# A change to a kernel

A Trainium2 kernel in raw Bass. Each change is traced through the code before it is run; then its result is given, and at the end why.

## The inputs

From the reference program:

~~~python
D_MODEL = 1024
BATCH = 1
SEQ = 512
DEPTH = 4
N_MIXERS = 3
N_A_LAYERS = (DEPTH + 2) // 3
N_B_LAYERS = (DEPTH + 1) // 3
N_C_LAYERS = DEPTH // 3
NORM_EPS = 1e-6
NEG_BIG = -1e30
LB_FLOOR = 1e-30
A_WIDTH = D_MODEL
A_HEAD_DIM = 128
A_HEADS = A_WIDTH // A_HEAD_DIM
A_CHUNK = 64
B_HEAD_DIM = 64
B_HEADS = D_MODEL // B_HEAD_DIM
B_WIDTH = B_HEADS * B_HEAD_DIM
DILATED_GROUPS = ((128, 1), (512, 4), (2048, 16))
B_N_GROUPS = len(DILATED_GROUPS)
ALIBI_MAX_EXP = 8.0
C_WIDTH = D_MODEL
C_CHUNK = 128
C_GROUPS = 8
C_GROUP_DIM = C_WIDTH // C_GROUPS
kernel_name = 'hybrid_hgrn2_dilated_gmlp'
_drawn_inputs = setup_inputs
def setup_inputs(seed: int = 0) -> dict:
    key = jax.random.key(seed)
    ks = jax.random.split(key, 16)
    nrm = jax.random.normal
    f32 = jnp.float32
    return {
        'x': nrm(ks[0], (BATCH, SEQ, D_MODEL), f32),
        'norm_w': 1.0 + 0.02 * nrm(ks[1], (DEPTH, D_MODEL), f32),
        'a_w_in': nrm(ks[2], (N_A_LAYERS, D_MODEL, 4 * A_WIDTH), f32) * D_MODEL ** -0.5,
        'a_lower_bounds': 0.1 * nrm(ks[3], (N_A_LAYERS, A_WIDTH), f32),
        'a_o_norm_w': 1.0 + 0.02 * nrm(ks[4], (N_A_LAYERS, A_HEAD_DIM), f32),
        'a_w_out': nrm(ks[5], (N_A_LAYERS, A_WIDTH, D_MODEL), f32) * A_WIDTH ** -0.5,
        'b_w_in': nrm(ks[6], (N_B_LAYERS, D_MODEL, (3 * B_N_GROUPS + 1) * B_WIDTH), f32) * D_MODEL ** -0.5,
        'b_q_norm_w': 1.0 + 0.02 * nrm(ks[7], (N_B_LAYERS, B_N_GROUPS, B_HEAD_DIM), f32),
        'b_k_norm_w': 1.0 + 0.02 * nrm(ks[8], (N_B_LAYERS, B_N_GROUPS, B_HEAD_DIM), f32),
        'b_w_out': nrm(ks[9], (N_B_LAYERS, B_WIDTH, D_MODEL), f32) * B_WIDTH ** -0.5,
        'c_w_in': nrm(ks[10], (N_C_LAYERS, D_MODEL, 3 * C_WIDTH), f32) * D_MODEL ** -0.5,
        'c_v_norm_w': 1.0 + 0.02 * nrm(ks[11], (N_C_LAYERS, C_WIDTH), f32),
        'c_v_norm_b': 0.02 * nrm(ks[12], (N_C_LAYERS, C_WIDTH), f32),
        'c_w_s': nrm(ks[13], (N_C_LAYERS, C_GROUPS, C_CHUNK, C_CHUNK), f32) * C_CHUNK ** -0.5,
        'c_b_s': 1.0 + 0.1 * nrm(ks[14], (N_C_LAYERS, C_GROUPS, C_CHUNK), f32),
        'c_w_out': nrm(ks[15], (N_C_LAYERS, C_WIDTH, D_MODEL), f32) * C_WIDTH ** -0.5,
    }
def setup_inputs(seed=0):
    import zlib
    import numpy as np
    out = dict(_drawn_inputs(seed))
    spreads = {}
    factors = {'a_lower_bounds': 8.0,
     'a_o_norm_w': 3.845,
     'b_q_norm_w': 8.0,
     'b_k_norm_w': 8.0,
     'c_v_norm_w': 8.0,
     'c_v_norm_b': 8.0}
    for name, (base, spread) in spreads.items():
        noise = np.random.default_rng([zlib.crc32(name.encode()), seed]).standard_normal(out[name].shape)
        drawn = base * np.exp(spread * noise) if base else spread * noise
        out[name] = __import__('jax').numpy.asarray(drawn.astype(out[name].dtype))
    for name, factor in factors.items():
        out[name] = (out[name] * factor).astype(out[name].dtype)
    return out
~~~

## The kernel

This version passes the check below. Parts that the changes do not touch are left out, as marked.

~~~python
from contextlib import ExitStack
import numpy as np
import concourse.bass as bass
from concourse import mybir
F32 = mybir.dt.float32
F32R = mybir.dt.float32r
U8 = mybir.dt.uint8
ALU = mybir.AluOpType
ACT = mybir.ActivationFunctionType
AX = mybir.AxisListType.X
P = 128
D = 1024
S = 512
# ... lines 14 to 34 left out
WINDOW = 32
# ... lines 36 to 47 left out
B_BANKS = B_UNITS + 2
V0_BANK, GATE_BANK = 4, 9
UNIT_BANK = (0, 1, 2, 3, 5, 6, 7, 8)
# ... lines 51 to 57 stand in the diff
ACC_OF = (HEADS * A_CHUNKS, HEADS * B_BANKS, 4 * TT + C_UG_CHUNKS, HEADS * A_CHUNKS)
ACC0 = [sum(ACC_OF[:n]) for n in range(4)]
def a_ring(par, c):
# ... lines 61 to 70 left out
    last = C_V_CHUNKS + C_UG_CHUNKS - 2
# ... lines 72 to 80 left out
    at = 3 * WINDOW // 2
# ... lines 82 to 87 left out
    before = np.where(j >= i, j - i - P, MASKED)
# ... lines 89 to 97 left out
def build(nc, x, norm_w, a_w_in, a_lower_bounds, a_o_norm_w, a_w_out, b_w_in, b_q_norm_w, b_k_norm_w,
# ... lines 99 to 105 left out
    with ctx:
# ... lines 107 to 136 left out
        at = 0
        a_qq, at = carve(at, 6, S)
        a_qq = a_qq.rearrange("p (h x) s -> p h x s", h=2)
        a_q, a_far, a_farthest = a_qq[:, :, 0], a_qq[:, :, 1], a_qq[:, :, 2]
        a_k, at = carve(at, 2, S)
        a_t, at = carve(at, 2, 2 * S)
        a_v, at = carve(at, 2, S)
        a_gate, at = carve(at, 2, S)
        a_sig, at = carve(at, 3, S)
        a_vt, at = carve(at, TT, P)
        a_sd, at = carve(at, TT, P)
        a_kt, at = carve(at, 3, P)
        a_st, at = carve(at, 3, P)
        a_sq, at = carve(at, TT, P)
        a_on, at = carve(at, TT, P)
        a_ss, at = carve(at, 3, TT)
        a_qk, at = carve(at, S + S // 2)
        a_sw, at = carve(at, TT, WINDOW)
        a_ones, at = carve(at, WINDOW)
        a_mask = sb("a_mask", [P, MASKS], U8)
        at = 0
        b_qk, at = carve(at, 6, S)
        b_v0, at = carve(at, TT, P)
        b_sg, at = carve(at, S)
        b_w, at = carve(at, S)
        b_t, at = carve(at, S)
        b_s0, at = carve(at, 2, 2, 256)
# ... lines 164 to 169 stand in the diff
        b_g, at = carve(at, 2, S)
        b_sq, at = carve(at, S)
        b_dist, at = carve(at, 4 * P)
        b_lse, at = carve(at, 2, S)
        b_d = b_lse[:, 0]
        b_ss, at = carve(at, 3 * TT * 4)
        b_rs, at = carve(at, 3 * TT * 4)
        b_m, at = carve(at, 4 * B_SLOTS)
        b_l, at = carve(at, 4 * B_SLOTS)
        b_rl, at = carve(at, 4 * B_SLOTS)
        b_lnl, at = carve(at, 4 * B_SLOTS)
        slope = sb("slope", [P, 48])
        at = 0
        c_v, at = carve(at, TT, D)
        c_base, at = carve(at, HEADS, P)
        c_ones, at = carve(at, P)
        c_ws, at = carve(at, HEADS, P)
        c_wt, at = carve(at, HEADS, P)
        c_bs, at = carve(at, HEADS, P)
        c_sp, at = carve(at, S)
        c_x2, at = carve(at, 2, S)
        c_z, at = carve(at, 2, S)
        c_u, at = carve(at, 2, S)
        c_g, at = carve(at, 2, S)
        c_st, at = carve(at, TT, 12)
        c_mv, at = carve(at, TT, 4)
        causal, at = carve(at, P)
        ps = [ctx.enter_context(nc.psum_tensor(f"ps{n}", [P, S], F32)) for n in (0, 1)]
        scores2 = ctx.enter_context(nc.psum_tensor("scores2", [P, 2 * S], F32))
        ps += [scores2[:, 0:S], scores2[:, S:2 * S]]
        ps += [ctx.enter_context(nc.psum_tensor(f"ps{n}", [P, S], F32)) for n in range(4, 8)]
        acc = ps[0:2]
        score = ps[2:4]
# ... lines 203 to 208 stand in the diff
        s_dist = sem("s_dist")
        s_x = [sem(f"s_x{t}") for t in range(TT)]
        s_normw = sem("s_normw")
# ... lines 212 to 279 left out
        s_biased = sem("s_biased")
# ... lines 281 to 283 left out
        pT_act = sem("pT_act")
        pT_dve = sem("pT_dve")
        bo_ready = sem("bo_ready")
# ... lines 287 to 294 left out
        t_copied = sem("t_copied")
        sg_done = sem("sg_done")
        bg_done = sem("bg_done")
        mg_sub = sem("mg_sub")
# ... lines 299 to 350 left out
        def h_banks(n, t):
            if t == 1:
                return score
# ... lines 354 to 356 left out
        def keys_from(u):
            return P if u == 0 else 0
        def slot_half(bank, k):
            return bank[:, k * 2 * P:(k + 1) * 2 * P]
# ... lines 361 to 469 left out
        def _(pe):
# ... lines 471 to 538 left out
            def lead_in(n):
# ... lines 540 to 557 left out
                if n == 0:
                    pe.wait_ge(h_lo, 6)
                    pe.wait_ge(s_const, 16 * SMALL_CONSTANTS)
                    nc.tensor.transpose(spare[:, 0:40], vec_rows[:], ident[0:40, 0:40]).then_inc(s_vecT, 1)
# ... lines 562 to 586 left out
            def layer_a(n, idx):
                H0 = HEADS * idx
                def body(j, par, proj, mix, end):
# ... lines 590 to 592 left out
                    later = not static(h) or h > H0
# ... lines 594 to 601 left out
                    def own_and_pairs():
# ... lines 603 to 605 left out
                        for at, wide in ((0, S), (S, S // 2)):
                            products = a_qk[:, at:at + wide].rearrange("p (t w c) -> p w t c", t=TT, w=WINDOWS)
                            for w in range(WINDOWS):
                                to = score[0][w * WINDOW:(w + 1) * WINDOW, at // 4:(at + wide) // 4]
# ... lines 610 to 612 left out
                    def quad_scores(r):
# ... lines 614 to 621 left out
                        for t in range(TT):
                            for w in range(WINDOWS if m < WINDOW else WINDOWS - 1):
                                rows = slice(w * WINDOW, (w + 1) * WINDOW)
                                keys = slice(t * P + w * WINDOW, t * P + (w + 1) * WINDOW)
                                if m < WINDOW:
                                    of = a_qq[:, prev, 0:2, keys].rearrange("p x (h c) -> p x h c", c=4 * m)[:, :, :, m:]
                                    to = bank[rows, t * 48:t * 48 + 48]
                                else:
                                    of = a_qq[:, prev, 0:3 - w, keys.start + m:keys.stop + m]
                                    to = bank[rows, t * 96:t * 96 + (3 - w) * m]
# ... lines 632 to 642 left out
                    def states():
# ... lines 644 to 646 left out
                        for t in range(TT - 1):
                            last = nc.tensor.matmul(score[0][:, t * P:(t + 1) * P], a_kt[:, t], a_vt[:, t],
                                                    start=True, stop=True)
                        last.then_inc(kv_ready, 1)
                    def values():
                        pe.wait_ge(sd_spread, h * SPREAD + SPREAD)
                        pe.wait_ge(st_step, h * 3 + 3)
                        if later:
                            pe.wait_ge(on_done, h)
                        for t in range(TT):
                            to = obank[:, t * P:(t + 1) * P]
                            last = nc.tensor.matmul(to, a_sd[:, t], a_vt[:, t], start=True, stop=(t == 0))
                            if t:
                                last = nc.tensor.matmul(to, a_q[:, prev, t * P:(t + 1) * P], a_st[:, t - 1],
                                                        start=False, stop=True)
                        last.then_inc(o_ready, 1)
                    def turn_o():
# ... lines 664 to 666 left out
                        for t in range(TT):
                            last = nc.tensor.transpose(turn[1][:, t * P:(t + 1) * P], a_on[:, t], ident[:])
                        last.then_inc(oT_ready, 1)
                    def bank_free(c):
                        first = static(i) and i == 0
                        if c == 0 and not first:
                            pe.wait_ge(v_act, i + H0)
                        if c == 1 and not first:
# ... lines 675 to 711 left out
                    if mix and not proj:
# ... lines 713 to 732 left out
                        values()
# ... lines 734 to 738 left out
                    steps = {}
                    if mix:
                        steps[1] = [turn_v]
                        for r, at in ((0, 4), (1, 11), (2, 17)):
                            steps[at] = [lambda r=r: quad_scores(r)]
                        steps[4].insert(0, own_and_pairs)
                        steps[21] = [turn_k]
                        steps[23] = [states]
                        steps[27] = [values]
                    if last_proj:
                        for k in range(3):
                            steps[24 + k] = [lambda k=k: gate_bank(k)]
                    if end:
                        steps.setdefault(3, []).append(turn_o)
                    if end and not mix:
                        for k in (KT - 3, KT - 2):
                            steps[3].append(lambda k=k: wide(n, k, (2, 3)))
                    for ks in range(len(A_PARTS) * KT):
# ... lines 757 to 768 left out
                        for step in steps.get(ks, ()):
                            step()
                iterations(body)
            def layer_b(n):
                def body(j, par, proj, mix, end):
# ... lines 774 to 776 left out
                    later = not static(h) or h > 0
                    def turn_qk(b, h=h, later=later):
# ... lines 779 to 785 left out
                        elif later:
                            pe.wait_ge((w_copied, w_diff)[b], h)
                        for t in range(TT):
                            of = b_raw[:, g * 4 + t, part * P:(part + 1) * P] if b < 6 else b_vf[:, t * P:(t + 1) * P]
                            last = nc.tensor.transpose(turn[b % 2][:, t * P:(t + 1) * P], of, ident[:])
                        last.then_inc(qkT_ready, 1)
                    def scores(w):
# ... lines 793 to 800 stand in the diff
                            tile = slice(t * P, (t + 1) * P)
                            for g in (1, 2) if stream else (0,):
                                for e in range(2):
                                    head = slice(e * 64, e * 64 + 64)
                                    if stream:
# ... lines 806 to 817 stand in the diff
                            else:
                                pe.wait_ge((pT_act, pT_dve)[e], h * B_SLOTS + w)
                            for at in range(keys_from(w), 4 * P, P):
                                k, key = divmod(at, 2 * P)
                                last = nc.tensor.transpose(turn[e][:, at:at + P], b_s[w % 2][:, k, e, key:key + P], ident[:])
                            last.then_inc(pT_ready, 1)
                    def values(w):
# ... lines 825 to 833 stand in the diff
                            t = 2 * (w % 2) + k
                            v = b_v[:, prev, c * TT + t] if stream else b_v0[:, t - 1 + c]
# ... lines 836 to 842 stand in the diff
                        pe.wait_ge(lse_done, h + 1)
                        pe.wait_ge(pT_act, h * B_SLOTS + B_SLOTS)
                        pe.wait_ge(pT_dve, h * B_SLOTS + B_SLOTS)
                        for stream in range(2):
                            for t in range(TT):
                                tile = slice(t * P, (t + 1) * P)
                                last = nc.tensor.transpose(turn[stream][:, tile], b_lse[:, stream, tile], ident[:])
                            last.then_inc(lseT_ready, 1)
                    def bank_free(v):
                        first = static(i) and i == 0
                        if v == 1 and not first:
# ... lines 854 to 856 left out
                        elif v >= 2 or v == 0 and not first:
# ... lines 858 to 860 left out
                    def first_half(*ks):
                        for k in ks:
                            if k == 0:
                                pe.wait_ge(vf_done, h + 1)
                                pe.wait_ge(bgate_done, h + 1)
                            wide(n, k, (0, 1))
                    def second_half(*ks):
                        pe.wait_ge(s_biased, h * B_SLOTS + B_SLOTS)
                        for k in ks:
# ... lines 870 to 880 stand in the diff
                        first_half(3)
                        turn_p(0)
# ... lines 883 to 900 stand in the diff
                    steps = {}
# ... lines 902 to 915 stand in the diff
                        steps[77] = [lambda: turn_qk(1, i, True)]
                    begin = 0
# ... lines 918 to 921 left out
                    for ks in range(begin, B_BANKS * KT):
# ... lines 923 to 945 left out
                        for step in steps.get(ks, ()):
                            step()
                iterations(body)
            def layer_c(n):
                def turn_weights():
                    pe.wait_ge(cw_masked, 1)
                    pe.wait_ge(h_lo, 8 * n + 8)
                    for g in range(HEADS):
                        last = nc.tensor.transpose(turn[g // 4][:, g % 4 * P:(g % 4 + 1) * P], c_ws[:, g], ident[:])
                    last.then_inc(cwT_ready, 1)
                def weight_sums():
                    pe.wait_ge(cwT_done, 1)
                    pe.wait_ge(c_ones_done, 1)
                    for half in range(2):
                        last = nc.tensor.matmul(turn[half][:], c_ones, c_wt[:, half * 4:half * 4 + 4],
# ... lines 961 to 1009 left out
        def _(act):
            def split_hi(slot, landed_at, ring, n):
                act.wait_ge(raw_landed[slot], landed_at)
                nc.scalar.activation(w_hi[:, ring], raw[:, slot], ACT.Copy).then_inc(hi_done, 1)
# ... lines 1014 to 1028 left out
            def square(n, t):
# ... lines 1030 to 1038 left out
                nc.scalar.activation(stat[:, 4 + t:5 + t], stat[:, t:t + 1], ACT.Sqrt, scale=1.0 / D,
                                     bias=eps[:]).then_inc(root_done, 1)
            def first_norm():
# ... lines 1042 to 1046 left out
                for half in range(2):
                    if half == 0:
                        act.wait_ge(nrow_spread, 2)
                    nc.scalar.activation(norm_b[:, half * S:(half + 1) * S], (obank, spare)[half][:],
                                         ACT.Copy).then_inc(nrow_copied, 1)
# ... lines 1052 to 1074 left out
            def set_hi(t):
# ... lines 1076 to 1078 left out
                nc.scalar.activation(spread(op_hi, t), gathered(e_hi, t), ACT.Copy).then_inc(op_hi_set, 1)
            def h_hi_part(n, t, half):
                act.wait_ge(xT_done, 8 * n + 2 * t + half + 1)
                nc.scalar.activation(h_part(hi_bufs, n, t, half), turned_part(n, t, half),
                                     ACT.Copy).then_inc(h_hi, 1)
# ... lines 1084 to 1086 left out
            def split_y(n, k):
                act.wait_ge(y_done, KT * n + k + 1)
                nc.scalar.activation(op_hi[:, k], y[:, k], ACT.Copy).then_inc(y_hi, 1)
# ... lines 1090 to 1094 left out
            def layer_a(n, idx):
                H0, A0, per = HEADS * idx, ACC0[n], len(A_PARTS)
                def body(j, par, proj, mix, end):
                    i = j * 2 + par
                    h = i + (H0 - 1)
                    later = not static(h) or h > H0
# ... lines 1101 to 1111 left out
                    if mix:
                        act.wait_ge(vT_ready, h + 1)
                        if later:
                            act.wait_ge(o_ready, h)
                        nc.scalar.activation(a_vt, turn[0][:].rearrange("p (t c) -> p t c", t=TT),
                                             ACT.Copy).then_inc(vT_done, 1)
                    def root(of):
# ... lines 1119 to 1121 left out
                        nc.scalar.activation(a_ss[:, 1], a_ss[:, 0], ACT.Sqrt, scale=1.0 / P,
                                             bias=eps[:]).then_inc(oroot_done, 1)
                    def spread_windows():
                        act.wait_ge(sd_done, h * KEPT + KEPT)
                        if later:
                            act.wait_ge(o_ready, h)
                        for w in range(WINDOWS):
                            of = slice(w * WINDOW, (w + 1) * WINDOW)
                            last = nc.scalar.activation(a_sd[of, :, of], a_sw[of], ACT.Copy)
                        last.then_inc(sd_spread, 1)
                    def keep_blocks():
                        act.wait_ge(g_ready, h * G_STEPS + G_STEPS)
                        for w in range(WINDOWS - 1):
                            keys = slice(w * WINDOW, (w + 1) * WINDOW)
                            of = score[1][keys, 0:384].rearrange("p (t c) -> p t c", t=TT)[:, :, 0:(3 - w) * WINDOW]
                            last = nc.scalar.activation(a_sd[keys, :, keys.stop:], of, ACT.Copy)
# ... lines 1138 to 1176 left out
                    if mix:
                        act.wait_ge(kT_ready, h + 1)
                        if later:
                            act.wait_ge(kv_ready, h)
                        nc.scalar.activation(a_kt, spare[:, 0:3 * P].rearrange("p (t c) -> p t c", t=3),
                                             ACT.Copy).then_inc(kT_done, 1)
# ... lines 1183 to 1188 left out
                    if proj:
# ... lines 1190 to 1192 left out
                        nc.scalar.activation(a_v[:, par], acc[0][:], ACT.Copy).then_inc(v_act, 1)
                    if last_proj:
                        split_out(n, (3,))
                    if mix:
# ... lines 1197 to 1199 left out
                        nc.scalar.activation(a_sq, obank[:].rearrange("p (t c) -> p t c", t=TT),
# ... lines 1201 to 1204 left out
            def layer_b(n):
                B0, per = ACC0[n], len(B_PARTS)
                def body(j, par, proj, mix, end):
                    i = j * 2 + par
                    h = i - 1
                    later = not static(h) or h > 0
                    prev = 1 - par
                    def qk_out(b, h=h, later=later):
# ... lines 1213 to 1218 stand in the diff
                        if g < 2 and static(h) and h == 0:
                            of, to = by_tile(turn[b % 2]), (tile_token, tile_residue)[g](to)
                        elif g == 0:
                            of, to = by_residue(turn[b % 2]), by_token(to)
                        nc.scalar.activation(to, of, ACT.Copy, scale=vec[:, col:col + 1]).then_inc(qkT_done, 1)
                    def v_out():
                        act.wait_ge(qkT_ready, h * B_TURNS + B_TURNS)
                        if later:
                            act.wait_ge(bo_ready, h * B_SLOTS - 2)
                        nc.scalar.activation(b_v0, turn[0][:].rearrange("p (t c) -> p t c", t=TT),
                                             ACT.Copy).then_inc(qkT_done, 1)
                    def exps(w, units):
                        act.wait_ge(m_done, h * B_SLOTS + (w + 1))
                        if later:
                            act.wait_ge(l_done, h * B_SLOTS + (w + 1 - B_SLOTS))
                        for k in units:
                            u = 2 * w + k
                            for e in range(2):
                                p = b_s[w % 2][:, k, e, keys_from(u):]
                                nc.scalar.activation(p, p, ACT.Exp, bias=b_m[:, 2 * u + e:2 * u + e + 1],
# ... lines 1239 to 1248 stand in the diff
                            act.wait_ge(lse_done, h)
                        nc.scalar.activation(b_lnl, b_l, ACT.Ln).then_inc(lnl_done, 1)
                    def weight_copy():
                        act.wait_ge(lseT_ready, h * 2 + 1)
                        if later:
                            act.wait_ge(mg_mul, h)
                        nc.scalar.activation(b_w, turn[0][:], ACT.Copy).then_inc(w_copied, 1)
# ... lines 1256 to 1258 left out
                    def dilated_out():
                        act.wait_ge(bo_ready, h * B_SLOTS + B_SLOTS)
                        if later:
                            act.wait_ge(mg_add, h)
                        nc.scalar.activation(by_token(b_t), by_residue(spare), ACT.Copy).then_inc(t_copied, 1)
                    def gate_sigmoid():
                        act.wait_ge(bgate_done, h + 1)
                        if later:
                            act.wait_ge(y_done, h + KT * n)
                        nc.scalar.activation(b_sg, b_g[:, prev], ACT.Sigmoid).then_inc(sg_done, 1)
                    def unit(u):
# ... lines 1270 to 1275 left out
                        else:
                            nc.scalar.activation(b_sq[:, 0:256], bank[:, 0:256], ACT.Square)
                            if u == TT and not (static(i) and i < 2):
                                act.wait_ge(bo_ready, i * B_SLOTS - B_SLOTS)
                            to = b_v[:, par].rearrange("p (g t) c -> p g t c", g=2)[:, :, u - TT]
                            last = nc.scalar.activation(to, bank[:, 256:512].rearrange("p (g c) -> p g c", g=2), ACT.Copy)
                        last.then_inc(u_act, 1)
                    def group0_v():
# ... lines 1284 to 1286 left out
                        nc.scalar.activation(by_token(b_vf), by_residue(acc[0]), ACT.Copy).then_inc(vf_done, 1)
                    def gate():
# ... lines 1289 to 1291 left out
                        nc.scalar.activation(by_token(b_g[:, par]), by_residue(acc[1]), ACT.Copy).then_inc(bgate_done, 1)
                    def roots(units=B_UNITS, of=slice(0, 3 * TT * 4)):
# ... lines 1294 to 1296 left out
                        nc.scalar.activation(b_rs[:, of], b_ss[:, of], ACT.Sqrt, scale=1.0 / 64,
                                             bias=eps[:]).then_inc(broot_done, 1)
# ... lines 1299 to 1305 left out
                    if mix and not proj:
# ... lines 1307 to 1310 left out
                        exps(0, both)
# ... lines 1312 to 1314 left out
                        exps(1, both)
                        p_out(0)
                        freed_y(5)
                        split_out(n, (4,))
                        p_out(1)
                        exps(2, both)
                        freed_y(6)
                        p_out(2)
                        exps(3, both)
                        split_out(n, (5,))
                        log_sums()
                        p_out(3)
# ... lines 1327 to 1360 left out
                        else:
                            plan.append((73.7, roots))
                    if mix:
# ... lines 1364 to 1371 stand in the diff
                        plan.append((46.5, gate_sigmoid))
                        plan.append((60, weight))
                    if static(i) and i == HEADS - 1:
# ... lines 1375 to 1381 left out
            def layer_c(n):
                C0 = ACC0[n]
                def weights_out():
                    act.wait_ge(cwT_ready, 1)
                    for half in range(2):
                        last = nc.scalar.activation(c_wt[:, half * 4:half * 4 + 4],
                                                    turn[half][:].rearrange("p (g c) -> p g c", g=4), ACT.Copy)
# ... lines 1389 to 1396 left out
                for p in range(LAYER_IN[n] // 2):
# ... lines 1398 to 1416 left out
                    if p == 4:
                        for t in range(TT):
                            act.wait_ge(cms_done, t + 1)
                            nc.scalar.activation(c_mv[:, t, 2:3], c_mv[:, t, 1:2], ACT.Sqrt,
                                                 bias=eps[:]).then_inc(croot_done, 1)
# ... lines 1422 to 1448 left out
        def _(dve):
# ... lines 1450 to 1459 left out
            def scale(n, t):
# ... lines 1461 to 1467 left out
                for half in range(2):
# ... lines 1469 to 1471 left out
                    weight = (obank, spare)[half][:] if n == 0 and t < 2 else norm_b[:, cols]
# ... lines 1473 to 1530 left out
            def bounds():
                steps = [0]
                def step(ins):
                    steps[0] += 1
                    ins.then_inc(bound_step, 1)
                    dve.wait_ge(bound_step, steps[0])
                dve.wait_ge(s_vecT, 1)
                nc.vector.tensor_copy(vec[:], spare[:, 0:40]).then_inc(vec_step, 1)
# ... lines 1539 to 1556 left out
            def layer_a(n, idx):
# ... lines 1558 to 1562 left out
                def body(j, par, proj, mix, end):
# ... lines 1564 to 1566 left out
                    later = not static(h) or h > H0
# ... lines 1568 to 1612 left out
                    def far_queries(r):
# ... lines 1614 to 1620 left out
                        to = slice(2, 4) if m < WINDOW else slice(1, 3)
# ... lines 1622 to 1624 left out
                    def farthest_queries(r):
# ... lines 1626 to 1631 left out
                        to, of = far[:, :, 1], far[:, :, 3]
                        if m == WINDOW:
                            to, of = a_farthest[:, prev].rearrange("p (b u m) -> p b u m", u=4, m=m)[:, :, 1], far[:, :, 2]
# ... lines 1635 to 1644 left out
                    def keep_pairs():
                        to = a_sw.rearrange("p t (b u) -> p t b u", u=2)[:, :, :, 1]
                        mask = a_mask[:, WINDOW:3 * WINDOW // 2].unsqueeze(1).to_broadcast([P, TT, WINDOW // 2])
                        of = score[0][:, P:3 * P // 2].rearrange("p (t b) -> p t b", t=TT)
                        nc.vector.copy_predicated(to, mask, of).then_inc(sd_done, 1)
                    def keep_quad(r, back):
                        m = QUADS[r]
                        nb = WINDOW // (4 * m)
                        to = a_sw.rearrange("p t (b c) -> p t b c", c=4 * m)[:, :, :, back * m:]
# ... lines 1654 to 1660 left out
                    def carry():
# ... lines 1662 to 1664 left out
                        nc.vector.tensor_copy(a_st[:, 0], score[0][:, 0:P]).then_inc(st_step, 1)
# ... lines 1666 to 1795 left out
            def layer_b(n):
                B0 = ACC0[n]
                dve.wait_ge(s_dist, 16)
                def body(j, par, proj, mix, end):
# ... lines 1800 to 1802 left out
                    later = not static(h) or h > 0
                    def unit(u):
# ... lines 1805 to 1816 left out
                        if u < TT:
                            to = b_ss[:, 0:32].rearrange("p (g t c) -> p g t c", g=2, t=TT)[:, :, t]
                            nc.vector.tensor_reduce(to, b_sq.rearrange("p (g c d) -> p g c d", g=2, c=4),
# ... lines 1820 to 1833 left out
                    def bias(w):
                        stream = w // 2
                        to_s = b_s[w % 2]
                        if w > 1 or later:
                            dve.wait_ge(pT_ready, h * 8 + 2 * (w - 1))
                        for e in range(2):
                            dve.wait_ge(s_ready, h * 8 + (2 * w + e + 1))
                            for g in (1, 2) if stream else (0,):
# ... lines 1842 to 1848 stand in the diff
                                    last = nc.vector.scalar_tensor_tensor(to_s[:, 1, e], dist, ratio, of[:, 1],
                                                                          ALU.mult, ALU.add)
                                else:
                                    dist = dist.unsqueeze(1).to_broadcast([P, 2, dist.shape[1]])
                                    last = nc.vector.scalar_tensor_tensor(to_s[:, :, e, to], dist, ratio, of[:, :, to],
                                                                          ALU.mult, ALU.add)
                        last.then_inc(s_biased, 1)
                    def peak(w):
                        of = b_s[w % 2]
                        dve.wait_ge(s_biased, h * B_SLOTS + (w + 1))
                        if w == 0:
                            nc.vector.tensor_reduce(b_m[:, 0:2], of[:, 0, :, P:], AX, ALU.max, negate=True)
                            last = nc.vector.tensor_reduce(b_m[:, 2:4], of[:, 1], AX, ALU.max, negate=True)
                        else:
                            last = nc.vector.tensor_reduce(b_m[:, 4 * w:4 * w + 4], of.rearrange("p k e c -> p (k e) c"),
                                                           AX, ALU.max, negate=True)
                        last.then_inc(m_done, 1)
                    def normalise(w):
                        of, p = slice(4 * w, 4 * w + 4), b_s[w % 2]
                        dve.wait_ge(e_done, h * 16 + (4 * w + 4))
                        nc.vector.reciprocal(b_rl[:, of], b_l[:, of]).then_inc(l_done, 1)
                        dve.wait_ge(l_done, h * B_SLOTS + (w + 1))
                        if w == 0:
                            nc.vector.tensor_tensor(p[:, 0, :, P:], p[:, 0, :, P:],
                                                    b_rl[:, 0:2].unsqueeze(2).to_broadcast([P, 2, P]), ALU.mult)
                            last = nc.vector.tensor_tensor(p[:, 1], p[:, 1],
                                                           b_rl[:, 2:4].unsqueeze(2).to_broadcast([P, 2, 2 * P]), ALU.mult)
                        else:
                            p = p.rearrange("p k e c -> p (k e) c")
                            last = nc.vector.tensor_tensor(p, p, b_rl[:, of].unsqueeze(2).to_broadcast([P, 4, 2 * P]),
                                                           ALU.mult)
# ... lines 1880 to 1889 stand in the diff
                        if later:
                            dve.wait_ge(lseT_ready, h * 2)
                        nc.vector.tensor_tensor(b_lse.rearrange("p s (c d) -> p (s c) d", d=64),
# ... lines 1893 to 1895 left out
                    def weight_difference():
                        dve.wait_ge(lseT_ready, h * 2 + 2)
                        dve.wait_ge(w_copied, h + 1)
                        nc.vector.tensor_tensor(by_token(b_w), by_residue(turn[1]), by_token(b_w),
                                                ALU.subtract).then_inc(w_diff, 1)
                    def merge_subtract():
                        dve.wait_ge(bo_ready, h * B_SLOTS + 2)
                        dve.wait_ge(t_copied, h + 1)
                        nc.vector.tensor_tensor(b_d, obank[:], b_t, ALU.subtract).then_inc(mg_sub, 1)
# ... lines 1905 to 1907 left out
                    def into_y():
                        dve.wait_ge(mg_sub, h + 1)
# ... lines 1910 to 1916 left out
                    if mix and not proj:
                        bias(0)
                        peak(0)
                        split_y(n, 3)
                        bias(1)
                        normalise(0)
                        peak(1)
                        split_y(n, 4)
                        p_out(0)
                        normalise(1)
                        bias(2)
                        peak(2)
                        split_y(n, 5)
                        p_out(1)
                        bias(3)
                        normalise(2)
                        peak(3)
                        p_out(2)
                        split_y(n, 6)
                        split_lo_out(n, 4)
                        normalise(3)
                        log_weights()
                        p_out(3)
# ... lines 1940 to 1946 left out
                    if proj:
# ... lines 1948 to 1962 left out
                        else:
                            plan.append((74.5, invert))
                            plan.append((74.6, norm_qk))
                            nj = j if par == 0 else j + 1
                            for c, at in after:
# ... lines 1968 to 1977 stand in the diff
                        plan.append((47.5, gate))
                        plan.append((64, into_y))
# ... lines 1980 to 1985 left out
            def layer_c(n):
# ... lines 1987 to 1990 left out
                def bases():
                    dve.wait_ge(c_sums_ready, 1)
                    for g in range(HEADS):
                        last = nc.vector.scalar_tensor_tensor(c_base[:, g], turn[g // 4][:, g % 4 * P:(g % 4 + 1) * P],
                                                              vec[:, 32 + g:33 + g], c_bs[:, g], ALU.mult, ALU.add)
                    last.then_inc(c_base_done, 1)
                def gelu(u, bank, width, to, meanwhile=()):
# ... lines 1998 to 2008 left out
                    nc.vector.tensor_tensor(to, z, bank, ALU.mult).then_inc(gelu_done, 1)
# ... lines 2010 to 2114 left out
~~~

## The check

Each version is built for the chip and then run in the instruction-level simulator with its race detector on. The run must end, and the outputs must be finite and agree with the reference within bounds. A version can fail by a data race, a semaphore race, a deadlock, NaN or inf, wrong values, a read of memory that it has not written, or a refusal by the build. The simulator fills memory that was never written with NaN and refuses most reads of bytes that still belong to an earlier tile.

## Change 1, to the kernel above

~~~diff
--- before.py
+++ after.py
@@ -51,7 +51,12 @@
 B_TURNS = 7
 QK_TURNS = (0, 1, 2, 3, 5, 6, 7)
 B_SLOTS = 4
-SLOT_AT = (4, 15, 26, 38, 50, 62)
+SCORES_AT = (4, 28)
+BIAS_AT = (4.5, 14.5, 28.5, 33.5)
+EXPS_AT = (8.5, 18.5, 32.5, 38.5)
+NORMAL_AT = (10.4, 22.1, 36.1, 44.1)
+TURN_AT = (15, 25, 39, 49)
+VALUES_AT = (28, 53)
 LAYER_IN = (HEADS * A_CHUNKS, HEADS * B_CHUNKS, C_V_CHUNKS + C_UG_CHUNKS, HEADS * A_CHUNKS)
 IN0 = [sum(LAYER_IN[:n]) + OUT_CHUNKS * n for n in range(4)]
 OUT0 = [IN0[n] + LAYER_IN[n] for n in range(4)]
@@ -164,6 +169,7 @@
         b_s1, at = carve(at, 2, 2, 256)
         b_s = (b_s0, b_s1)
         b_pt, at = carve(at, 2, S)
+        b_p = (b_pt, b_qk[:, 0:2], b_pt, b_qk[:, 0:2])
         b_raw, at = carve(at, 3 * TT, 256)
         b_v, at = carve(at, 2, 2 * TT, P)
         b_vf, at = carve(at, S)
@@ -203,6 +209,7 @@
         turn = ps[4:6]
         obank = ps[6]
         spare = ps[7]
+        slot_banks = (score, (obank, spare), score, turn)
         s_ident = sem("s_ident")
         s_const = sem("s_const")
         s_mask = sem("s_mask")
@@ -793,8 +800,16 @@
                         stream = w // 2
                         if w % 2 == 0:
                             pe.wait_ge(qkT_done, h * B_TURNS + (6 if stream else 2))
-                        if w or later:
-                            pe.wait_ge(s_biased, h * B_SLOTS + w)
+                        if w == 0 and later:
+                            pe.wait_ge(s_biased, h * B_SLOTS - 1)
+                        if w == 1 and later:
+                            pe.wait_ge(mg_sub, h)
+                            pe.wait_ge(t_copied, h)
+                        if w == 2:
+                            pe.wait_ge(s_biased, h * B_SLOTS + 1)
+                        if w == 3:
+                            pe.wait_ge(pT_act, h * B_SLOTS + 2)
+                            pe.wait_ge(pT_dve, h * B_SLOTS + 2)
                         for k in range(2):
                             u = 2 * w + k
                             t = u % TT
@@ -806,12 +821,14 @@
                                         to, keys = slice((g - 1) * P, g * P), tile
                                     else:
                                         to, keys = slice(keys_from(u), 2 * P), slice(max(t - 1, 0) * P, (t + 1) * P)
-                                    last = nc.tensor.matmul(slot_half(score[e], k)[:, to], b_qk[head, 2 * g, tile],
+                                    last = nc.tensor.matmul(slot_half(slot_banks[w][e], k)[:, to], b_qk[head, 2 * g, tile],
                                                             b_qk[head, 2 * g + 1, keys], start=True, stop=True)
                                     if k == 1 and g != 1:
                                         last.then_inc(s_ready, 1)
                     def turn_p(w):
                         pe.wait_ge(p_done, h * B_SLOTS + (w + 1))
+                        if w == 2:
+                            pe.wait_ge(s_biased, h * B_SLOTS + B_SLOTS)
                         for e in range(2):
                             if w == 0:
                                 pe.wait_ge(qkT_done, h * B_TURNS + B_TURNS)
@@ -825,9 +842,8 @@
                         stream = w // 2
                         pe.wait_ge(pT_act, h * B_SLOTS + (w + 1))
                         pe.wait_ge(pT_dve, h * B_SLOTS + (w + 1))
-                        if w % 2 == 0 and later:
-                            pe.wait_ge((mg_sub, t_copied)[stream], h)
                         if w == 0:
+                            pe.wait_ge(s_biased, h * B_SLOTS + 2)
                             pe.wait_ge(qkT_done, h * B_TURNS + B_TURNS)
                         for at in range(keys_from(w), 4 * P, P):
                             k, c = divmod(at // P, 2)
@@ -836,7 +852,7 @@
                             for e in range(2):
                                 head = slice(e * 64, e * 64 + 64)
                                 last = nc.tensor.matmul((obank, spare)[stream][head, t * P:(t + 1) * P], v[:, head],
-                                                        b_pt[:, e, at:at + P], start=(c == 0 or at == keys_from(w)),
+                                                        b_p[w][:, e, at:at + P], start=(c == 0 or at == keys_from(w)),
                                                         stop=(c == 1))
                         last.then_inc(bo_ready, 1)
                     def turn_lse():
@@ -870,11 +886,11 @@
                             wide(n, k, (2, 3))
                     if mix and not proj:
                         scores(0)
+                        scores(1)
                         turn_qk(2)
                         turn_qk(3)
                         first_half(0)
                         turn_qk(4)
-                        scores(1)
                         turn_qk(5)
                         first_half(1, 2)
                         turn_qk(6)
@@ -883,18 +899,18 @@
                         scores(2)
                         first_half(4)
                         turn_p(1)
+                        first_half(5)
+                        scores(3)
                         values(0)
-                        scores(3)
-                        first_half(5)
                         values(1)
+                        first_half(6)
                         turn_p(2)
                         second_half(0)
-                        values(2)
-                        first_half(6)
                         second_half(1)
                         turn_p(3)
                         second_half(2, 3)
                         turn_lse()
+                        values(2)
                         values(3)
                         second_half(4, 5, 6)
                         return
@@ -902,14 +918,11 @@
                     if mix:
                         for b in range(B_TURNS):
                             steps.setdefault(QK_TURNS[b], []).append(lambda b=b: turn_qk(b))
-                        for s in range(B_SLOTS + 2):
-                            at = steps.setdefault(SLOT_AT[s], [])
-                            if s < B_SLOTS:
-                                at.append(lambda w=s: scores(w))
-                            if s >= 2:
-                                at.append(lambda w=s - 2: values(w))
-                            if 1 <= s <= B_SLOTS:
-                                at.append(lambda w=s - 1: turn_p(w))
+                        for w in range(B_SLOTS):
+                            steps.setdefault(SCORES_AT[w // 2], []).append(lambda w=w: scores(w))
+                        for w in range(B_SLOTS):
+                            steps.setdefault(VALUES_AT[w // 2], []).append(lambda w=w: values(w))
+                            steps.setdefault(TURN_AT[w], []).append(lambda w=w: turn_p(w))
                         steps[57] = [turn_lse]
                     if static(i) and i == HEADS - 1:
                         steps[74] = [lambda: turn_qk(0, i, True)]
@@ -1213,6 +1226,8 @@
                         act.wait_ge(qkT_ready, h * B_TURNS + (b + 1))
                         if later:
                             act.wait_ge(s_ready, h * 8)
+                            if b < 2:
+                                act.wait_ge(bo_ready, h * B_SLOTS)
                         g, part = divmod(b, 2)
                         col = 18 + 3 * part + g
                         of, to = turn[b % 2][:], b_qk[:, b]
@@ -1239,10 +1254,10 @@
                                                      accum_out=b_l[:, 2 * u + e:2 * u + e + 1]).then_inc(e_done, 1)
                     def p_out(w):
                         act.wait_ge(pT_ready, h * 8 + (2 * w + 1))
-                        if w or later:
-                            act.wait_ge(bo_ready, h * B_SLOTS + w)
+                        if w > 1 or w == 0 and later:
+                            act.wait_ge(bo_ready, h * B_SLOTS + w - 1)
                         first = keys_from(w)
-                        nc.scalar.activation(b_pt[:, 0, first:], turn[0][:, first:], ACT.Copy).then_inc(pT_act, 1)
+                        nc.scalar.activation(b_p[w][:, 0, first:], turn[0][:, first:], ACT.Copy).then_inc(pT_act, 1)
                     def log_sums():
                         act.wait_ge(e_done, h * 16 + 16)
                         if later:
@@ -1364,8 +1379,8 @@
                         for b in range(B_TURNS):
                             plan.append((QK_TURNS[b] + 1, v_out if b == 6 else lambda b=b: qk_out(b)))
                         for w in range(B_SLOTS):
-                            plan.append((SLOT_AT[w] + 4.5, lambda w=w: exps(w, (0, 1))))
-                            plan.append((SLOT_AT[w + 1] + 0.8, lambda w=w: p_out(w)))
+                            plan.append((EXPS_AT[w], lambda w=w: exps(w, (0, 1))))
+                            plan.append((TURN_AT[w] + 0.8, lambda w=w: p_out(w)))
                         plan.append((46, log_sums))
                         plan.append((58, weight_copy))
                         plan.append((63, dilated_out))
@@ -1842,7 +1857,7 @@
                                 to = slice((g - 1) * P, g * P) if stream else slice(0, 2 * P)
                                 dist = b_dist[:, 2 * P * stream:][:, to]
                                 ratio = slope[:, bass.ds(h * 2 + (16 * g + e), 1)]
-                                of = score[e][:].rearrange("p (k c) -> p k c", k=2)
+                                of = slot_banks[w][e][:].rearrange("p (k c) -> p k c", k=2)
                                 if w == 0:
                                     nc.vector.scalar_tensor_tensor(to_s[:, 0, e, P:], dist[:, P:], ratio, of[:, 0, P:],
                                                                    ALU.mult, ALU.add)
@@ -1880,10 +1895,10 @@
                         last.then_inc(p_done, 1)
                     def p_out(w):
                         dve.wait_ge(pT_ready, h * 8 + (2 * w + 2))
-                        if w or later:
-                            dve.wait_ge(bo_ready, h * B_SLOTS + w)
+                        if w > 1 or w == 0 and later:
+                            dve.wait_ge(bo_ready, h * B_SLOTS + w - 1)
                         first = keys_from(w)
-                        nc.vector.tensor_copy(b_pt[:, 1, first:], turn[1][:, first:]).then_inc(pT_dve, 1)
+                        nc.vector.tensor_copy(b_p[w][:, 1, first:], turn[1][:, first:]).then_inc(pT_dve, 1)
                     def log_weights():
                         dve.wait_ge(lnl_done, h + 1)
                         dve.wait_ge(m_done, h * B_SLOTS + B_SLOTS)
@@ -1968,10 +1983,10 @@
                                 plan.append((at, lambda c=c: split_lo_chunk(IN0[n], len(B_PARTS), nj, 1 - par, c, b_ring)))
                     if mix:
                         for w in range(B_SLOTS):
-                            plan.append((SLOT_AT[w] + 0.5, lambda w=w: bias(w)))
-                            plan.append((SLOT_AT[w] + 0.6, lambda w=w: peak(w)))
-                            plan.append((SLOT_AT[w] + (6.4 if w == 0 else 8), lambda w=w: normalise(w)))
-                            plan.append((SLOT_AT[w + 1] + 0.9, lambda w=w: p_out(w)))
+                            plan.append((BIAS_AT[w], lambda w=w: bias(w)))
+                            plan.append((BIAS_AT[w] + 0.1, lambda w=w: peak(w)))
+                            plan.append((NORMAL_AT[w], lambda w=w: normalise(w)))
+                            plan.append((TURN_AT[w] + 0.9, lambda w=w: p_out(w)))
                         plan.append((46.2, log_weights))
                         plan.append((59, weight_difference))
                         plan.append((63.5, merge_subtract))
~~~

### Trace

1. The hunks in order.
- Constants: `SLOT_AT` is replaced by `SCORES_AT`, `BIAS_AT`, `EXPS_AT`, `NORMAL_AT`, `TURN_AT` and `VALUES_AT`.
- `b_p`: slots 1 and 3 take `b_qk[:, 0:2]`; slots 0 and 2 keep `b_pt`.
- `slot_banks`: scores go to ps2/3, ps6/7, ps2/3 and ps4/5.
- PE `scores`: new waits on `s_biased`, `mg_sub`, `t_copied`, `pT_act` and `pT_dve`; new target banks.
- PE `turn_p(2)`: new wait on `s_biased`.
- PE `values`: the waits on `mg_sub`/`t_copied` go, `s_biased` comes, and the operand is `b_p[w]`.
- PE tail (`if mix and not proj`): `scores(1)`, `scores(3)`, `first_half(5)`, `first_half(6)` and `values(2)` move.
- PE steps: new step numbers.
- ACT: `qk_out` waits on `bo_ready` for b < 2; `p_out` has a new count and target; plan times change.
- DVE: `bias` reads `slot_banks`; `p_out` changes as on ACT; plan times change. The tail lists of ACT and DVE do not change.

2. Do the score banks stay safe? `scores(0)` of head h waits `s_biased >= 4h-1`, so biases 0, 1 and 2 of head h-1 are done, and bias(2) is the last reader of ps2/3. `scores(2)` waits 4h+1, so bias(0) is done. For h=3 the counts are 11 and 13. Closed.

3. ps6/7 first hold slot 1, then the outputs. `scores(1)` waits `mg_sub >= h` and `t_copied >= h`, the last readers of `obank` and `spare` for head h-1. `values(0)` waits `s_biased >= 4h+2`, so bias(1) has read both banks. `values(2)` writes `spare` later on the same PE queue, and the Trainium skill's tensor engine page states that matmuls start and complete in program order. The removed `mg_sub`/`t_copied` wait is covered by `scores(1)`. For h=0 nothing is awaited. The earlier users of those banks belong to the lead-in, whose lines are left out; what orders them is likely a wait in the left-out lines of the projection iteration (i=0).

4. ps4/5 in slot 3. `scores(3)` waits `pT_act` and `pT_dve >= 4h+2`, so both copies of `turn_p(1)` are out. `turn_p(2)` waits `s_biased >= 4h+4`, so bias(3) has read. `turn_lse` waits for four p_outs. Closed.
Two row tiles never meet in one bank in `scores`: e=0 (partitions 0-63) uses element 0 of the pair and e=1 uses element 1.

5. `b_qk[:, 0:2]` as P^T storage. Only g=0 reads parts 0 and 1, in `scores(0)` and `scores(1)`. Streams 2 and 3 read parts 2 to 5. `p_out(1)` waits for `pT_ready` from `turn_p(1)`, which PE issues after `scores(1)`. The next head's `qk_out(0/1)` waits `bo_ready >= 4h`, so `values(3)` of the previous head has read. The early turns at steps 74 and 77 pass h=i, and that count is met by step 53. DVE writing part 1 after ACT wrote it is ordered through `qkT_done` and PE. Closed.

6. `p_out` counts: w=0 waits 4h-1 (`values(2)` of the previous head), w=2 waits 4h+1, w=3 waits 4h+2. Slot 1 waits for none, but its storage was last read as P^T by `values(3)` of head h-1, before the `qk_out` of this head. No early overwrite.

7. Steady schedule for a middle head.
- PE: 4 scores 0,1; 15 turn 0; 25 turn 1; 28 scores 2,3 then values 0,1; 39 turn 2; 49 turn 3; 53 values 2,3; 57 lse.
- ACT: exps at 8.5, 18.5, 32.5, 38.5; p_out at 15.8, 25.8, 39.8, 49.8.
- DVE: bias at 4.5, 14.5, 28.5, 33.5; normalise at 10.4, 22.1, 36.1, 44.1; p_out at 15.9, 25.9, 39.9, 49.9.
`turn_p(1)` at 25 needs normalise(1) at 22.1, which needs exps(1) at 18.5, which needs peak(1) at 14.6. Bias(3) needs `pT_ready` 8h+4 from step 25. `log_sums` at 46 follows exps(3). Every printed wait points to an earlier time. Closed.

8. The tail, head 7. The new PE order is: scores 0, scores 1, turn_qk and first_half(0..3), turn_p(0), scores 2, first_half(4), turn_p(1), `first_half(5)`, scores 3, values 0, values 1, `first_half(6)`, `turn_p(2)`, and so on.
The unchanged DVE order is: bias 0, peak 0, split_y 3, bias 1, normalise 0, peak 1, split_y 4, p_out 0, normalise 1, bias 2, peak 2, split_y 5, p_out 1, bias 3, normalise 2, peak 3, `p_out(2)`, `split_y(n, 6)`.

9. Does each `first_half(k)` find its `split_y(k)` reachable? For k=4, DVE needs normalise(0) and peak(1) first, which ask only for scores 0 and 1 and exps(0). For k=5, DVE must pass p_out(0), normalise(1), bias(2) and peak(2); these need `turn_p(0)` and `scores(2)`, both issued before. Both close.

10. For k=6, DVE reaches `split_y(n, 6)` only after `p_out(2)`. That begins with `dve.wait_ge(pT_ready, h * 8 + (2 * w + 2))`: with h=7 and w=2 the value is 62. The first two `turn_p` calls bring `pT_ready` to 60. The other two increments come from `turn_p(2)`, which PE now issues after `first_half(6)`. Before the change `turn_p(2)` stood ahead of `first_half(6)`, so the two lists agreed.

11. Does `first_half(6)` wait for that split? It calls `wide(n, 6, (0, 1))`, the output projection with head 6 of y. The body of `wide` and the DVE `split_y` are left out. ACT's `split_y` writes `op_hi[:, k]` from `y[:, k]`, and the DVE call of the same name, beside `split_lo_out`, fits the low part of the same column. A product that uses both parts must wait for both. The old placing, each `first_half(k)` reachable after `split_y(k)`, fits such a wait. If it exists, PE waits for DVE's split 6 and DVE waits for PE's turn 2 in every run. Only a `wide` that uses the high part alone would escape, since ACT has `freed_y(6)` before its `p_out(2)`.

12. Remaining operands. PSUM is one input of `scalar_tensor_tensor`, as before, and both new copies read PSUM and write SBUF. `b_p[w][:, e, ...]` has the shape of `b_pt`. No space grows.

13. Weighing. Banks, storage and steady counts close; the riskiest new storage, `b_qk[:, 0:2]`, closes by the `bo_ready` wait in `qk_out`. The tail shows an order inversion: `first_half(6)` stands before `turn_p(2)`, while the DVE split for column 6 stands behind the copy of `turn_p(2)`. The forecast is a deadlock in the last head of layer B, resting on the unprinted wait in `wide`.

Verdict before the run: it deadlocks (chance of passing: 30 in 100).

### Result

The version deadlocked.

~~~text
DeadlockException: Deadlock detected!
simulate(): machine quiescent with 18 timeline(s) still parked — deadlock:
  Core 0: PE waits for DVE, DVE waits for PE.
  Core 0: PE is stuck at I-6327 (Matmult, kernel.py:495): y_lo (Sem140) is 14 and must be >= 15. DVE I-14207 (TensorTensor, kernel.py:1514) would add 1, but comes 2 instructions after I-14204, where DVE is stuck; 17 more instructions would add to it.
  Core 0: DVE is stuck at I-14204 (EventSemaphore, just before kernel.py:1901): pT_ready (Sem183) is 60 and must be >= 62. PE I-6339 (Matmult, kernel.py:839) would add 1, but comes 10 instructions after I-6327, where PE is stuck; 3 more instructions would add to it.
  Core 0: SP is stuck at I-314 (DMACopy, kernel.py:416): y_lo (Sem140) is 14
~~~

## Trying a fix

Steps 10 and 11 found this fault. PE I-6327 is in `first_half(6)`, wanting `y_lo` 15 of 14. DVE I-14204 is in `p_out(2)`, wanting `pT_ready` 62 of 60. `turn_p(2)` must precede `first_half(6)`; its old place after `second_half(0)` also keeps the previous order of output products.

~~~diff
--- before.py
+++ after.py
@@ -904,7 +904,7 @@
                         values(0)
                         values(1)
-                        first_half(6)
                         turn_p(2)
                         second_half(0)
+                        first_half(6)
                         second_half(1)
                         turn_p(3)
~~~

`turn_p(2)` needs `p_done` 31 and `s_biased` 32, both from DVE work ahead of I-14204. It brings `pT_ready` to 62, and DVE then reaches `split_y(n, 6)`. `p_out(2)` and `p_out(3)` need only `bo_ready` 29 and 30, from `values(0)` and `values(1)`, so the late `values(2)` holds up neither. What remains is a hidden race, in the new bank uses or the left-out layer boundaries; the known cycle is gone. Chance of passing: 84 in 100.

The patched version passed the check.

The run confirms that the two waits no longer form a cycle, and that the late `values(2)` holds up neither remaining copy. The patch cures the fault and adds no wait. It gives up the change's move of `first_half(6)` ahead of `turn_p(2)`; the rest of the tail order stays. The place straight behind `turn_p(2)`, ahead of `second_half(0)`, was not tested. The patched version was not run on a chip.

## Why change 1 failed

A call may stand ahead of another in one engine's list only if nothing it awaits comes after work fed by the other. Before the change, `turn_p(2)` stood ahead of `first_half(6)`, which protected these lines. In-order issue is the Trainium skill's: VectorE is strict FIFO, and TensorE pulls only LDWEIGHTS ahead, its matmuls staying in program order. A chip would therefore hang too (not run).

The trace in hindsight. Step 10 decided it, and it holds. Step 11 supplied the other half from left-out lines, taking it as likely that `wide` waits for DVE's split; the message bears this out with its wait on `y_lo` and removes the doubt about a product using the high part alone. Step 3's closing for the first head also rested on left-out lines; the patched version passed with it.

One false wording stands in step 5: "Streams 2 and 3 read parts 2 to 5". `stream = w // 2` is only 0 or 1; slots 2 and 3, both stream 1, read those parts. The finding there is unaffected.

To carry over. When calls are reordered in one engine's list, pair each moved call with its producers in the other engines' lists, and check that nothing ahead of such a producer waits, directly or through a third engine, for work now issued after the moved call.
